# A change to a kernel

A Trainium2 kernel in Tile. Each change is traced through the code before it is run; then its result is given, and at the end why.

## The inputs

From the reference program:

~~~python
D_MODEL = 2048
BATCH = 1
SEQ = 256
DEPTH = 2
N_A_LAYERS = DEPTH // 2
N_B_LAYERS = DEPTH - N_A_LAYERS
SSM_GROUP = 16
SSM_GROUPS = D_MODEL // SSM_GROUP
SSM_STATE = 64
SCAN_CHUNK = 128
DT_MIN = 1e-3
DT_MAX = 1e-1
HEAD_DIM = 128
N_HEADS = D_MODEL // (2 * HEAD_DIM)
D_FF = 4 * D_MODEL
ROPE_THETA = 10000.0
Q_BLOCK = 128
EPS = 1e-6
LAMBDA_STD = 0.1
kernel_name = 's5_diffattn_yoco_hybrid'
_drawn_inputs = setup_inputs
def setup_inputs(seed: int = 0) -> dict:
    key = jax.random.key(seed)
    ks = jax.random.split(key, 32)
    f32 = jnp.float32
    D, G, N, P = D_MODEL, SSM_GROUPS, SSM_STATE, SSM_GROUP
    def nrm(k, shape, std):
        return jax.random.normal(k, shape, f32) * std
    def gain(k, shape):
        return 1.0 + 0.02 * jax.random.normal(k, shape, f32)
    n_idx = jnp.arange(N, dtype=f32)
    return {
        'x': jax.random.normal(ks[0], (BATCH, SEQ, D), f32),
        'mix_pre_g': gain(ks[1], (DEPTH, D)),
        'mix_post_g': gain(ks[2], (DEPTH, D)),
        'mlp_pre_g': gain(ks[3], (DEPTH, D)),
        'mlp_post_g': gain(ks[4], (DEPTH, D)),
        'ssm_w_in': nrm(ks[5], (N_A_LAYERS, D, D), D ** -0.5),
        'ssm_a_re': -0.5 + 0.01 * jax.random.normal(ks[6], (N_A_LAYERS, G, N), f32),
        'ssm_a_im': math.pi * n_idx + 0.01 * jax.random.normal(ks[7], (N_A_LAYERS, G, N), f32),
        'ssm_log_dt': jax.random.uniform(ks[8], (N_A_LAYERS, G), f32, math.log(DT_MIN), math.log(DT_MAX)),
        'ssm_b_re': nrm(ks[9], (N_A_LAYERS, G, N, P), (0.5 / P) ** 0.5),
        'ssm_b_im': nrm(ks[10], (N_A_LAYERS, G, N, P), (0.5 / P) ** 0.5),
        'ssm_c_re': nrm(ks[11], (N_A_LAYERS, G, P, N), (0.5 / N) ** 0.5),
        'ssm_c_im': nrm(ks[12], (N_A_LAYERS, G, P, N), (0.5 / N) ** 0.5),
        'ssm_d': nrm(ks[13], (N_A_LAYERS, D), 1.0),
        'ssm_w_glu': nrm(ks[14], (N_A_LAYERS, D, 2 * D), D ** -0.5),
        'kv_norm_g': gain(ks[15], (D,)),
        'w_kv': nrm(ks[16], (D, 2 * D), D ** -0.5),
        'attn_w_q': nrm(ks[17], (N_B_LAYERS, D, D), D ** -0.5),
        'lam_q1': nrm(ks[18], (N_B_LAYERS, HEAD_DIM), LAMBDA_STD),
        'lam_k1': nrm(ks[19], (N_B_LAYERS, HEAD_DIM), LAMBDA_STD),
        'lam_q2': nrm(ks[20], (N_B_LAYERS, HEAD_DIM), LAMBDA_STD),
        'lam_k2': nrm(ks[21], (N_B_LAYERS, HEAD_DIM), LAMBDA_STD),
        'attn_subln_g': gain(ks[22], (N_B_LAYERS, 2 * HEAD_DIM)),
        'attn_w_o': nrm(ks[23], (N_B_LAYERS, D, D), D ** -0.5),
        'mlp_w_up': nrm(ks[24], (DEPTH, D, D_FF), D ** -0.5),
        'mlp_w_down': nrm(ks[25], (DEPTH, D_FF, D), D_FF ** -0.5),
    }
def setup_inputs(seed=0):
    import zlib
    import numpy as np
    out = dict(_drawn_inputs(seed))
    spreads = {}
    factors = {'mix_pre_g': 3.195,
     'mix_post_g': 2.824,
     'mlp_pre_g': 3.263,
     'mlp_post_g': 3.559,
     'ssm_a_re': 8.0,
     'kv_norm_g': 4.644,
     'lam_k1': 8.0,
     'lam_q2': 8.0,
     'attn_subln_g': 6.137}
    for name, (base, spread) in spreads.items():
        noise = np.random.default_rng([zlib.crc32(name.encode()), seed]).standard_normal(out[name].shape)
        drawn = base * np.exp(spread * noise) if base else spread * noise
        out[name] = __import__('jax').numpy.asarray(drawn.astype(out[name].dtype))
    for name, factor in factors.items():
        out[name] = (out[name] * factor).astype(out[name].dtype)
    return out
~~~

## The kernel

This version passes the check below. Parts that the changes do not touch are left out, as marked.

~~~python
import math
from contextlib import ExitStack
import numpy as np
import concourse.bass as bass
import concourse.tile as tile
from concourse import mybir
from concourse.masks import make_identity
F32 = mybir.dt.float32
F32R = mybir.dt.float32r
I32 = mybir.dt.int32
AF = mybir.ActivationFunctionType
ALU = mybir.AluOpType
AX = mybir.AxisListType
PSUM = bass.MemoryType.PSUM
DRAM = bass.MemoryType.DRAM
MUL, ADD, SUB, MAX, MIN = ALU.mult, ALU.add, ALU.subtract, ALU.max, ALU.min
N32 = 20
FINE = 512
NFINE = 6
GRP = 4
NADD = 5
GRPK = 2
ORDER = "P0 W W W W P1 W W W W D0 P2 D1 P3 W W W W D2 P4 D3 P5 W W W W D4 P6 D5 P7 D6 D7"
P = 128
D = 2048
L = 256
NT = D // P
G = 128
NS = 64
SG = 16
NH = 8
HD = 128
EPS = 1e-6
ROUND = 12582912.0
LAMBDA_INIT = 0.8 - 0.6 * math.exp(-0.3)
(G_MIXPRE0, G_MIXPOST0, G_MLPPRE0, G_MLPPOST0, G_MIXPRE1, G_MIXPOST1, G_MLPPRE1, G_MLPPOST1, G_KV) = range(9)
def trunk(tc, io, stop=None):
    nc = tc.nc
    V, S, T, GP = nc.vector, nc.scalar, nc.tensor, nc.gpsimd
    DMA = nc.sync
    cnt = [0]
    def nm(s):
        cnt[0] += 1
        return f"{s}_{cnt[0]}"
    def bc(ap, axis, n):
        a = ap.unsqueeze(axis)
        sh = list(a.shape)
        sh[axis] = n
        return a.broadcast_to(sh)
    def dview(ap, offset, dims):
        return bass.AP(ap.tensor, ap.offset + offset, dims)
    ctx = ExitStack()
    def pool(name, **kw):
        return ctx.enter_context(tc.tile_pool(name=name, **kw))
    cons = pool("cons", bufs=1)
    pg = pool("pg", bufs=4, space=PSUM)
    pm = pool("pm", bufs=4, space=PSUM)
    def gbank():
        return pg.tile([P, 512], F32, name=nm("gb"), tag="g")
    def mbank():
        return pm.tile([P, 512], F32, name=nm("mb"), tag="m")
    ident = cons.tile([P, P], F32, name="ident")
    ones = cons.tile([P, P], F32, name="ones")
    gains = cons.tile([P, 9 * NT + 2], F32, name="gains")
    eps = cons.tile([P, 1], F32, name="eps")
    h = cons.tile([P, NT, L], F32, name="h")
    y = cons.tile([P, NT, L], F32, name="y")
    xa = cons.tile([P, NT // 2, 2 * L], F32R, name="xa")
    make_identity(nc, ident)
    V.memset(ones, 1.0)
    V.memset(eps, EPS)
    def gain(which, dt):
        return gains[:, which * NT + dt : which * NT + dt + 1]
    class Slots:
        def __init__(self):
            self.pools, self.n = {}, 0
        def set(self, name, p, k):
            if k:
                self.pools[name] = (p, k)
            else:
                self.pools.pop(name, None)
            self.n = 0
        def next(self):
            order = [p for p, k in self.pools.values() for _ in range(k)]
            self.n += 1
            return order[(self.n - 1) % len(order)]
    raws, splits = Slots(), Slots()
    raws.set("main", pool("wr", bufs=2), 2)
    fine = [0]
    pinned = []
    mark = [None, None]
    def pin(skip, n):
        pinned[:] = [()] * skip + [[i.ins for i in mark]] * n
    def chunk(dram, split=True):
        raw = raws.next().tile([P, 2048], F32, name=nm("raw"), tag="raw")
        DMA.dma_start(raw, dram)
        if not split:
            return raw
        p = splits.next()
        hi = p.tile([P, 2048], F32R, name=nm("whi"), tag="whi")
        lo = p.tile([P, 2048], F32R, name=nm("wlo"), tag="wlo")
        n = 2048
        if fine[0] > 0:
            fine[0] -= 1
            n = FINE
        with ExitStack() as es:
            pin = pinned.pop(0) if pinned else ()
            for i in pin:
                es.enter_context(tc.issue_after(i))
            for c in range(0, 2048, n):
                S.copy(hi[:, c : c + n], raw[:, c : c + n])
                V.tensor_tensor(lo[:, c : c + n], raw[:, c : c + n], hi[:, c : c + n].bitcast(F32), op=SUB)
        return hi, lo
    late = {}
    def tmp(tag, n=L, bufs=None, pool_=None):
        return (pool_ or late["small"]).tile([P, n], F32, name=nm(tag), tag=tag, bufs=bufs)
    class Moving:
        def __init__(self, a, b):
            self.p = (a, b)
        def both(self, kt):
            return self.p[kt // 8][:, kt % 8, :]
        def hi(self, kt):
            return self.p[kt // 8][:, kt % 8, 0:L]
        def lo(self, kt):
            return self.p[kt // 8][:, kt % 8, L : 2 * L]
    def split_to(dst, dt, src):
        mark[0] = S.copy(dst.hi(dt), src)
        mark[1] = V.tensor_tensor(dst.lo(dt), src, dst.hi(dt).bitcast(F32), op=SUB)
    def gemm_b(jobs, x, kts, group=1, tail=1):
        i = 0
        while i < len(jobs):
            n = group if i == 0 else 1
            cur = jobs[i : i + n]
            one = [i + j >= len(jobs) - tail for j in range(len(cur))]
            i += n
            ws = [j[0]() for j in cur]
            pss = [gbank() for _ in cur]
            nk = len(kts)
            for ki, kt in enumerate(kts):
                for (hi, lo, off), ps, o in zip(ws, pss, one):
                    c = slice(off + ki * P, off + ki * P + P)
                    f, l = ki == 0, ki == nk - 1
                    if o:
                        T.matmul(ps[:, 0:L], hi[:, c], x.hi(kt), start=f, stop=False)
                        T.matmul(ps[:, 0:L], hi[:, c], x.lo(kt), start=False, stop=False)
                        T.matmul(ps[:, 0:L], lo[:, c], x.hi(kt), start=False, stop=l)
                    else:
                        T.matmul(ps, hi[:, c], x.both(kt), start=f, stop=False)
                        T.matmul(ps[:, L : 2 * L], lo[:, c], x.hi(kt), start=False, stop=l)
            for j, ps, o in zip(cur, pss, one):
                j[1]((ps, None if o else cross(ps)))
    def added(acc, out, other=None):
        ps, cr = acc
        if cr is None and other is None:
            S.copy(out, ps[:, 0:L])
        elif cr is None:
            V.tensor_tensor(out, ps[:, 0:L], other, op=ADD)
        elif other is None:
            V.tensor_tensor(out, ps[:, 0:L], cr, op=ADD)
        else:
            V.tensor_tensor(out, other, cr, op=ADD)
            V.tensor_tensor(out, out, ps[:, 0:L], op=ADD)
    def gemm_f32(jobs, x, nk):
        for get, ev in jobs:
            w, off = get()
            ps = gbank()
            for kt in range(nk):
                T.matmul(ps[:, 0:L], w[:, off + kt * P : off + kt * P + P], x[:, kt, :], start=(kt == 0), stop=(kt == nk - 1))
            ev((ps, None))
    def cross(ps):
        cr = tmp("cr", bufs=2)
        S.copy(cr, ps[:, L : 2 * L])
        return cr
    class SumSq:
        def __init__(self):
            self.acc = self.last = None
        def add(self, src):
            if self.last is not None:
                if self.acc is None:
                    self.acc = self.last
                else:
                    if self.acc.name.startswith("ssq_"):
                        old, self.acc = self.acc, tmp("acc_ssq", bufs=1)
                    else:
                        old = self.acc
                    mark[1] = V.tensor_tensor(self.acc, old, self.last, op=ADD)
            self.last = tmp("ssq", bufs=4)
            mark[0] = S.activation(self.last, src, AF.Square)
        def mean_eps(self, n):
            ps = mbank()
            T.matmul(ps[:, 0:L], ones, self.acc, start=True, stop=False)
            T.matmul(ps[:, 0:L], ones, self.last, start=False, stop=True)
            return ps[:, 0:L], 1.0 / n
    class SumSqPE:
        def __init__(self):
            self.q, self.n = [], 0
            self.ps = mbank()
        def add(self, src):
            sq = tmp("ssq", bufs=4)
            S.activation(sq, src, AF.Square)
            self.q.append(sq)
            if len(self.q) == 4:
                for j, sq in enumerate(self.q):
                    T.matmul(self.ps[32 * j : 32 * j + 32, 0:L], ones[:, 0:32], sq, start=(self.n == 0), stop=(self.n == 3), tile_position=(0, 32 * j))
                self.q = []
                self.n += 1
        def mean_eps(self, n):
            s4 = tmp("n1", bufs=1, pool_=late["p"])
            S.copy(s4, self.ps[:, 0:L])
            ps = mbank()
            T.matmul(ps[:, 0:L], ones, s4, start=True, stop=True)
            return ps[:, 0:L], 1.0 / (32 * n)
    def rstd_of(sums):
        ps, scale = sums
        sd = tmp("n1", bufs=1, pool_=late["p"])
        S.activation(sd, ps, AF.Sqrt, bias=eps, scale=scale)
        r = tmp("rst", bufs=2, pool_=late["p"])
        V.reciprocal(r, sd)
        return r
    def rvar_of(sums):
        ps, scale = sums
        ms = tmp("n1", bufs=1, pool_=late["p"])
        V.tensor_scalar(ms, ps, scale, EPS, op0=MUL, op1=ADD)
        r = tmp("rst", bufs=2, pool_=late["p"])
        V.reciprocal(r, ms)
        return r
    def finish(gpost, r):
        banks = []
        for i in range(NADD):
            ps = mbank() if i < 2 else gbank()
            T.matmul(ps, ident, h[:, 2 * i : 2 * i + 2, :].rearrange("p j t -> p (j t)"), start=True, stop=False)
            banks.append(ps)
        for i in range(NT // 2):
            hv = h[:, 2 * i : 2 * i + 2, :]
            for dt in (2 * i, 2 * i + 1):
                V.scalar_tensor_tensor(y[:, dt, :], y[:, dt, :], gain(gpost, dt), r, op0=MUL, op1=MUL)
            yv = y[:, 2 * i : 2 * i + 2, :]
            if i >= len(banks):
                V.tensor_tensor(hv, hv, yv, op=ADD)
            else:
                T.matmul(banks[i], ident, yv.rearrange("p j t -> p (j t)"), start=False, stop=True)
                S.copy(hv, banks[i].rearrange("p (j t) -> p j t", t=L))
            DMA.dma_start(io["out"][2 * i * P : 2 * i * P + 2 * P, :].rearrange("(j p) t -> p j t", p=P), hv)
    def post_norm(ss, gpost, outs):
        fine[0] = NFINE
        r = rstd_of(ss.mean_eps(D))
        if outs is None:
            return finish(gpost, r)
        ss2 = SumSqPE()
        for dt in range(NT):
            t = tmp("t", bufs=2)
            V.scalar_tensor_tensor(t, y[:, dt, :], gain(gpost, dt), r, op0=MUL, op1=MUL)
            V.tensor_tensor(h[:, dt, :], h[:, dt, :], t, op=ADD)
            for dst, gpre in outs[:1]:
                pre(dst, dt, gpre)
            ss2.add(h[:, dt, :])
        return ss2
    def pre(dst, dt, gpre):
        S.activation(dst.hi(dt), h[:, dt, :], AF.Copy, scale=gain(gpre, dt))
        V.scalar_tensor_tensor(dst.lo(dt), h[:, dt, :], gain(gpre, dt), dst.hi(dt).bitcast(F32), op0=MUL, op1=SUB)
    def s5():
        right = ExitStack()
        def rp(name, **kw):
            return right.enter_context(tc.tile_pool(name=name, side="right", **kw))
        tb = rp("tb", bufs=1)
        dr = rp("dr", bufs=1, space=DRAM)
        rot_scr = dr.tile([P, 2, 64, 32], F32, name="rot_scr")
        T1 = tb.tile([P, 9, G], F32, name="T1")
        T2 = tb.tile([P, 9, G], F32, name="T2")
        rho_n = tb.tile([P, 64], F32, name="rho_n")
        AR = tb.tile([P, 8, G], F32, name="AR")
        AI = tb.tile([P, 8, G], F32, name="AI")
        dd = tb.tile([P, 32, 2, SG], F32, name="dd")
        sg = ExitStack()
        ps_ = sg.enter_context(tc.tile_pool(name="sg", bufs=1, side="right", reuse_waits="tile"))
        def st(n=NS, tag=None):
            return ps_.tile([P, n], F32, name=nm("st"), tag=tag or nm("stt"))
        are, aim, ldt = st(), st(), st(1)
        DMA.dma_start(ldt, io["log_dt"])
        DMA.dma_start(aim, io["a_im"])
        DMA.dma_start(are, io["a_re"])
        DMA.dma_start(gains, io["gains"])
        xg = h
        w_first = []
        for q in range(4):
            parts = 4 if q == 0 else 1
            if q < 2:
                w = raws.next().tile([P, 2048], F32, name=nm("raw"), tag="raw")
                w_first.append(w)
            for i in range(parts):
                n = 4 // parts
                k0 = 4 * q + n * i
                DMA.dma_start(xg[:, k0 : k0 + n, :], io["xP"][:, k0 * L : (k0 + n) * L].rearrange("p (k t) -> p k t", t=L))
                if q < 2:
                    c = slice(512 * n * i, 512 * n * (i + 1))
                    DMA.dma_start(w[:, c], io["w_in"][q][:, c])
            for dt in range(4 * q, 4 * q + 4):
                S.activation(xg[:, dt, :], xg[:, dt, :], AF.Copy, scale=gain(G_MIXPRE0, dt))
        def tt(o, a, b, op):
            V.tensor_tensor(o, a, b, op=op)
            return o
        def exp_acc(x, n):
            xc, t, kf, r, q, s = (st(n) for _ in range(6))
            V.tensor_scalar(xc, x, -87.0, 88.0, op0=MAX, op1=MIN)
            V.tensor_scalar(t, xc, 1.4426950408889634, ROUND + 127.0, op0=MUL, op1=ADD)
            V.tensor_scalar(kf, t, ROUND + 127.0, None, op0=SUB)
# ... lines 307 to 314 left out
        step = exp_acc(ldt, 1)
        lre = st()
        V.tensor_scalar(lre, are, -1e-4, None, op0=MIN)
        ex, th = st(), st()
        V.tensor_scalar(ex, lre, step, None, op0=MUL)
        V.tensor_scalar(th, aim, step, None, op0=MUL)
        mag = exp_acc(ex, NS)
        t, kf, r = st(), st(), st()
        V.tensor_scalar(t, th, 1.0 / (2 * math.pi), ROUND, op0=MUL, op1=ADD)
        V.tensor_scalar(kf, t, ROUND, None, op0=SUB)
# ... lines 325 to 329 left out
        V.tensor_scalar(r, r, 0.5, None, op0=MUL)
# ... lines 331 to 335 left out
        V.scalar_tensor_tensor(sn, sn, 1.0, r, op0=ADD, op1=MUL)
# ... lines 337 to 339 left out
        V.tensor_scalar(cs, cs, 1.0, None, op0=ADD)
# ... lines 341 to 343 left out
        V.scalar_tensor_tensor(ui, sn, 2.0, cs, op0=MUL, op1=MUL)
        pw = ps_.tile([P, 9, 2, NS], F32, name="pw")
# ... lines 346 to 349 left out
        sa = ps_.tile([P, 9, NS], F32, name="sa")
        sb = ps_.tile([P, 9, NS], F32, name="sb")
        def cmul(o_re, o_im, ar, ai, br, bi, n):
            a, b = sa[:, 0:n, :], sb[:, 0:n, :]
            tt(a, ar, br, MUL)
            tt(b, ai, bi, MUL)
            tt(o_re, a, b, SUB)
            tt(a, ar, bi, MUL)
            tt(b, ai, br, MUL)
            tt(o_im, a, b, ADD)
        for src, n in ((1, 1), (2, 2), (4, 4)):
# ... lines 361 to 365 left out
        nai = ps_.tile([P, 8, NS], F32, name="nai")
        V.tensor_scalar(nai, pw[:, 0:8, 1, :], -1.0, None, op0=MUL)
        par = ps_.tile([P, 8, 2, 2, NS], F32, name="par")
# ... lines 369 to 392 left out
        Bt = ps_.tile([P, 9, 3, NS], F32, name="Bt")
# ... lines 394 to 408 left out
        for k in range(3):
# ... lines 410 to 419 left out
            else:
                u8 = ps_.tile([P, 3, 2, NS], F32, name="u8")
# ... lines 422 to 425 left out
        ps = mbank()
        for i in range(3):
            T.transpose(ps[:, i * P : i * P + P], u8[:, i].rearrange("p r n -> p (r n)"), ident)
        up = ps_.tile([P, 5, 2, 64], F32, name="up")
        for hf in range(2):
            q = slice(64 * hf, 64 * hf + 64)
            v = ps[q, 0 : 3 * P].rearrange("p (i j h) -> p i j h", i=3, h=2)
            S.copy(up[q, 0, :, :], v[:, 0:2, :, hf])
            S.copy(rho_n[q, :], v[:, 2, :, hf])
        rot = ps_.tile([P, 2, 64, 32], F32, name="rot")
        ra = ps_.tile([P, 64, 16], F32, name="ra")
        rb = ps_.tile([P, 64, 16], F32, name="rb")
        V.memset(rot[:, 0, :, 0:1], 1.0)
        V.memset(rot[:, 1, :, 0:1], 0.0)
        for k in range(5):
            n = 1 << k
            Ur, Ui = up[:, k, 0, :], up[:, k, 1, :]
            if k < 4:
                s1, s2 = st(tag="sq1"), st(tag="sq2")
                tt(s1, Ur, Ur, MUL)
                tt(s2, Ui, Ui, MUL)
# ... lines 447 to 458 left out
        pat = ps_.tile([P, 2, SG], F32, name="pat")
        dskip = ps_.tile([P, 32, SG], F32, name="dskip")
        for j in range(4):
            o = 32 * j
            S.copy(pat[o : o + 32, 0, :], ident[o : o + 32, o + 16 : o + 32])
            S.copy(pat[o : o + 32, 1, :], ident[o : o + 32, o : o + 16])
            DMA.dma_start(dskip[o : o + 32], dview(io["d_skip"], j * SG, [[0, 32], [4 * SG, 32], [1, SG]]))
        V.tensor_tensor(dd, bc(dskip, 2, 2), bc(pat, 1, 32), op=MUL)
        sg.close()
        z32 = rp("z32", bufs=1).tile([P, 8, L], F32, name="z32")
        uns = ExitStack()
        un = uns.enter_context(tc.tile_pool(name="un", bufs=2, side="right", reuse_waits="tile"))
        rho_t = [un.tile([P, 2, 8, 32], F32, name=nm("rho"), tag=f"rho{i}", bufs=1) for i in range(2)]
        STt = [un.tile([P, 2, 2, 4, 32], F32, name=nm("STt"), tag=f"ST{i}", bufs=1) for i in range(2)]
        for i in range(2):
            V.memset(rho_t[i][:, :, :, 0:1], 0.0)
            V.memset(STt[i][:, :, :, :, 0:1], 0.0)
        Mt = [un.tile([P, 16, 8, SG], F32, name=nm("M"), tag=f"M{i}", bufs=1) for i in range(2)]
        E01 = [un.tile([P, 16, 3, SG], F32, name=nm("E01"), tag=f"E01{i}", bufs=1) for i in range(2)]
        for i in range(2):
            GP.memset(Mt[i], 0.0)
            GP.memset(E01[i][:, :, 0, :], 0.0)
        def ut(tag, shape, bufs=None):
            return un.tile([P] + list(shape), F32, name=nm(tag), tag=tag, bufs=bufs)
        us = {}
        z2 = Moving(xa, None)
        rstd_tok = tb.tile([P, 2], F32, name="rstd_tok")
        def token_stats():
            for e in range(2):
                xt = y[:, 8 * e : 8 * e + 8, :].rearrange("p a b -> p (a b)")
                DMA.dma_start(xt, io["x_tok"][:, e * D : e * D + D])
                S.activation(xt, xt, AF.Square, accum_out=rstd_tok[:, e : e + 1])
            V.tensor_scalar(rstd_tok, rstd_tok, 1.0 / D, EPS, op0=MUL, op1=ADD)
            S.activation(rstd_tok, rstd_tok, AF.Sqrt)
            V.reciprocal(rstd_tok, rstd_tok)
        def w_in_block(b):
            u = ut("u", [2, 512], bufs=1)
            pss = [gbank(), gbank()]
            for kq in range(4):
                w = w_first[kq] if b == 0 and kq < 2 else chunk(io["w_in"][b * 4 + kq], split=False)
                for k4 in range(4):
                    kt = 4 * kq + k4
# ... lines 501 to 507 left out
            for e in range(2):
                S.activation(u[:, e, :], pss[e], AF.Copy, scale=rstd_tok[:, e : e + 1])
            for q in range(2):
                V.transpose(Vb[:, 16 * q : 16 * q + 16, :], u[:, :, 256 * q : 256 * q + 256].rearrange("p e (g q) -> p g e q", q=SG))
            us[b] = Vb
            yield
        held = {}
        def prep(hh):
# ... lines 516 to 523 left out
            for jj in range(2):
# ... lines 525 to 532 left out
                E = ut("E", [8, P], bufs=3)
# ... lines 534 to 539 left out
                F = ut("F", [8, 9, SG], bufs=4)
# ... lines 541 to 554 left out
            M = Mt[par]
# ... lines 556 to 560 left out
        def data(hh):
            b, half = divmod(hh, 2)
            par = hh % 2
            Es, Fs, M = held.pop(hh)
            Vh = us[b][:, 16 * half : 16 * half + 16, :]
            pst = mbank()
            for jj in range(2):
                for g4 in range(4):
                    for ri in range(2):
                        for gh in range(2):
                            g = 2 * g4 + gh
                            o = (2 * jj + ri) * P + 32 * g4
                            T.matmul(pst[64 * gh : 64 * gh + 64, o : o + 32], Es[jj][:, g, 64 * ri : 64 * ri + 64],
                                Vh[:, 8 * jj + g, :], start=True, stop=True, tile_position=(0, 64 * gh))
            rt = ut("rt", [2, 8, 32], bufs=2)
            r0 = rot_scr[:, :, 8 * hh : 8 * hh + 8, :]
            nc.gpsimd.dma_start(rt, r0)
            cosT, sinT = (rt[:, i].rearrange("p (j g) c -> p j (g c)", j=2) for i in range(2))
            rho = rho_t[par]
            S.copy(rho[:, :, :, 1:32], bc(bc(rho_n[:, 8 * hh : 8 * hh + 8], 1, 2), 3, 31))
            t1 = ut("t1", [2, 2, P], bufs=1)
            t2 = ut("t2", [2, 2, P], bufs=1)
            pv = pst.rearrange("p (j r x) -> p j r x", j=2, r=2)
            V.tensor_tensor(t1, pv, bc(cosT, 2, 2), op=MUL)
            V.tensor_tensor(t2, pv, bc(sinT, 2, 2), op=MUL)
            zt_ = ut("z", [2, 2, P], bufs=1)
            V.tensor_tensor(zt_[:, 0], t1[:, :, 0, :], t2[:, :, 1, :], op=ADD)
            V.tensor_tensor(zt_[:, 1], t1[:, :, 1, :], t2[:, :, 0, :], op=SUB)
            zf = zt_.rearrange("p r j x -> p (r j x)")
            V.tensor_tensor_scan(zf, rho.rearrange("p r g c -> p (r g c)"), zf, 0.0, op0=MUL, op1=ADD)
            zv = zt_.rearrange("p r j x -> p j r x")
            V.tensor_tensor(t1, zv, bc(cosT, 2, 2), op=MUL)
            V.tensor_tensor(t2, zv, bc(sinT, 2, 2), op=MUL)
            ST = STt[par]
            t1v = t1.rearrange("p j r (g c) -> p j r g c", c=32)
            t2v = t2.rearrange("p j r (g c) -> p j r g c", c=32)
            for gh in range(2):
                q = slice(64 * gh, 64 * gh + 64)
                V.tensor_tensor(ST[0:64, :, gh, :, 1:32], t1v[q, :, 0, :, 0:31], t2v[q, :, 1, :, 0:31], op=SUB)
                V.tensor_tensor(ST[64:128, :, gh, :, 1:32], t1v[q, :, 1, :, 0:31], t2v[q, :, 0, :, 0:31], op=ADD)
            psy = mbank()
            for jj in range(2):
                for gh in range(2):
                    outs = [psy[32 * i : 32 * i + 32, (2 * jj + gh) * P : (2 * jj + gh) * P + P] for i in range(4)]
                    for g4 in range(4):
                        gl = 8 * jj + 2 * g4 + gh
                        T.matmul(outs[g4], Vh[:, gl, :], M[:, gl].rearrange("p t q -> p (t q)"), start=True, stop=False, tile_position=(0, 32 * g4))
                    for g4 in range(4):
                        f = Fs[jj][:, 2 * g4 + gh, 1:9, :].rearrange("p d q -> p (d q)")
                        T.matmul(outs[g4], ST[:, jj, gh, g4, :], f, start=False, stop=True, tile_position=(0, 32 * g4))
            yT = ut("yT", [2, 8, 32], bufs=1)
            for jj in range(2):
                V.transpose(yT[:, jj], psy[:, jj * 256 : jj * 256 + 256].rearrange("p (h t q) -> p t h q", h=2, q=SG))
            yf = yT.rearrange("p j t c -> p j (t c)")
            if hh < 4:
                S.activation(z32[:, 2 * hh : 2 * hh + 2, :], yf, AF.Gelu_apprx_tanh)
            else:
                S.activation(yf, yf, AF.Gelu_apprx_tanh)
                for jj in range(2):
                    split_to(z2, 2 * (hh - 4) + jj, yf[:, jj])
        acc_v, acc_g = y, h
        def glu_half(kh, ss):
            jobs = []
            for i in range(NT):
                box = {}
                def get(half, i=i, box=box):
                    if not box:
                        sp = kh == 1 or 2 * i >= N32
                        w = chunk(io["w_glu"][kh * NT + i], split=sp)
                        box["w"] = w if sp else (w,)
                    return box["w"] + (1024 * half,)
                def ev_first(ps, acc, i=i):
                    added(ps, acc[:, i, :])
                def ev_g(ps, i=i, box=box):
                    t = box["g"] = tmp("t", bufs=2)
                    added(ps, t, acc_g[:, i, :])
                    S.activation(t, t, AF.Sigmoid)
                    if i == NT - 1:
                        S.activation(rstd_tok[:, 0:1], t[:, 0:1], AF.Sqrt)
                def ev_v(ps, i=i, box=box):
                    t = tmp("t", bufs=2)
                    added(ps, t, acc_v[:, i, :])
                    o = y[:, i, :].rearrange("p (c t) -> p t c", t=8)
                    V.tensor_tensor(o, t.rearrange("p (t c) -> p t c", c=32), box["g"].rearrange("p (t c) -> p t c", c=32), op=MUL)
                    ss.add(y[:, i, :])
                    if i % 4 == 3:
                        q = i // 4
                        DMA.dma_start(h[:, 4 * q : 4 * q + 4, :], io["xN"][:, 4 * q * L : (4 * q + 4) * L].rearrange("p (k t) -> p k t", k=4))
                if kh == 0:
                    jobs.append((lambda f=get: f(0), lambda ps, f=ev_first: f(ps, acc_v)))
                    jobs.append((lambda f=get: f(1), lambda ps, f=ev_first: f(ps, acc_g)))
                else:
                    jobs.append((lambda f=get: f(1), ev_g))
                    jobs.append((lambda f=get: f(0), ev_v))
            if kh == 0:
                gemm_f32(jobs[:N32], z32, 8)
                raws.set("gx", gx, 2)
                splits.set("gx", gx, 2)
                for dt in range(8):
                    split_to(z1, dt, z32[:, dt, :])
                gemm_b(jobs[N32:], z1, list(range(8)))
            else:
                gemm_b(jobs, z2, list(range(8)), tail=6)
        from itertools import chain
        ws = chain(*(w_in_block(b) for b in range(4)))
        for o in ORDER.split():
            if o == "W":
                next(ws)
            elif o[0] == "P":
                prep(int(o[1]))
            else:
                data(int(o[1]))
        uns.close()
        late["small"] = pool("small", bufs=2)
        splits.set("main", pool("wa", bufs=2), 2)
        late["p"] = pool("late", bufs=2)
        late["xb"] = late["p"].tile([P, NT // 2, 2 * L], F32R, name="xb", bufs=1)
        z1 = Moving(late["xb"], None)
        gx = rp("gx", bufs=2, reuse_waits="tile")
        glu_half(0, None)
        ss = SumSq()
        glu_half(1, ss)
        raws.set("gx", None, 0)
        splits.set("gx", None, 0)
        right.close()
        return ss
    def mlp(layer, x, a, r2_of, ss_out, group):
        for f in range(4):
            jobs = []
            for i in range(NT):
                def get(i=i, f=f):
                    return chunk(io[f"w_up{layer}"][f * NT + i]) + (0,)
                def ev(ps, i=i):
                    t = tmp("t", bufs=2)
                    if ps[1] is None:
                        src = ps[0][:, 0:L]
                        V.scalar_tensor_tensor(t, src, 0.0, r2_of(), op0=MAX, op1=MUL)
                        V.scalar_tensor_tensor(t, src, 0.0, t, op0=MAX, op1=MUL)
                    else:
                        added(ps, t)
                        V.scalar_tensor_tensor(t, t, 0.0, t, op0=MAX, op1=MUL)
                        V.tensor_tensor(t, t, r2_of(), op=MUL)
                    split_to(a, i, t)
                jobs.append((get, ev))
            gemm_b(jobs, x, list(range(NT)), group=group if f == 0 else 1)
            pin(1, 1)
            jobs = []
            for i in range(NT):
                def get(i=i, f=f):
                    return chunk(io[f"w_down{layer}"][f * NT + i]) + (0,)
                def ev(ps, i=i, f=f):
                    added(ps, y[:, i, :], y[:, i, :] if f else None)
                    if f == 3:
                        ss_out.add(y[:, i, :])
                jobs.append((get, ev))
            fine[0] = max(fine[0], 6)
            gemm_b(jobs, a, list(range(NT)))
            if f == 3:
                pin(2, 1)
    class Rope:
        def __init__(self, ss):
            self.ss = ss
            self.t = late["p"].tile([P, 2, L], F32, name="rope", bufs=1)
            DMA.dma_start(self.t, io["rope"].rearrange("p (i t) -> p i t", i=2))
            self.tok = None
        def ready(self):
            if self.tok is None:
                r = rstd_of(self.ss.mean_eps(D))
                self.cs, self.sn = self.t[:, 0, :], self.t[:, 1, :]
                V.tensor_tensor(self.cs, self.cs, r, op=MUL)
                V.tensor_tensor(self.sn, self.sn, r, op=MUL)
                ps = mbank()
                for i in range(2):
                    T.transpose(ps[:, i * P : i * P + P], r[:, i * P : i * P + P], ident)
                self.tok = late["p"].tile([P, 2], F32, name="rtok", bufs=1)
                S.copy(self.tok, ps[:, 0 : 2 * P].rearrange("p (a b) -> p a b", b=P)[:, :, 0])
        def evac(self, acc, dst):
            self.ready()
            t = tmp("t", bufs=2)
            added(acc, t)
            m = tmp("t", bufs=2)
            V.tensor_tensor(m[0:64], t[64:128], self.sn[64:128], op=MUL)
            V.tensor_tensor(m[64:128], t[0:64], self.sn[0:64], op=MUL)
            V.tensor_tensor(t, t, self.cs, op=MUL)
            V.tensor_tensor(dst, t, m, op=ADD)
    def k_jobs(rope, kT):
        return [
            (lambda i=i: chunk(io["w_k"][i]) + (0,), lambda acc, i=i: rope.evac(acc, kT[:, i, :]))
            for i in range(NT)
        ]
    def attention(rope, kT, xkv, xq, o_s, pa):
        mask = pa.tile([P, P], F32, name="mask", bufs=1)
        lamv = pa.tile([P, 4, HD], F32, name="lamv", tag="osq", bufs=1)
        DMA.dma_start(mask, io["mask"])
        DMA.dma_start(lamv, dview(io["lamv"], 0, [[0, P], [HD, 4], [1, HD]]))
        d1 = pa.tile([P, 2], F32, name="d1", bufs=1)
        lp = pa.tile([P, 2, HD], F32, name="lp", tag="oo", bufs=2)
        V.tensor_tensor(lp, lamv[:, 0:2, :], lamv[:, 2:4, :], op=MUL)
        V.reduce_sum(d1, lp, axis=AX.X)
        S.activation(d1, d1, AF.Exp)
        lam = pa.tile([P, 1], F32, name="lam", bufs=1)
        V.scalar_tensor_tensor(lam, d1[:, 0:1], LAMBDA_INIT, d1[:, 1:2], op0=ADD, op1=SUB)
        gsub = pa.tile([P, 2], F32, name="gsub", bufs=1)
# ... lines 764 to 766 left out
        scale = HD ** -0.5
        qts, pTs = {}, {}
        pend = []
        def softmax(hd):
            pr = []
            for m in range(2):
# ... lines 773 to 777 left out
                if m == 0:
                    s = pTs[hd] = pa.tile([P, 3 * P], F32, name=nm("pT"), tag=f"pT{hd}", bufs=1)
# ... lines 780 to 800 left out
        def turn(hd, s1):
            pt = mbank()
            for i in range(3):
                T.transpose(pt[:, i * P : i * P + P], s1[:, i * P : i * P + P], ident)
            S.copy(s1, pt[:, 0 : 3 * P])
        def output(hd, v):
            pT = pTs[hd]
            po = mbank()
            for et in range(2):
                c = slice((hd % 2) * L + et * P, (hd % 2) * L + et * P + P)
                T.matmul(po[:, et * L : et * L + L], v[:, 0, c], pT[:, 0:L], start=True, stop=False)
                T.matmul(po[:, et * L + P : et * L + L], v[:, 1, c], pT[:, L : 3 * P], start=False, stop=True)
            sq = tmp("osq", n=512, bufs=1, pool_=pa)
            S.activation(sq, po, AF.Square)
            pn = mbank()
            for et in range(2):
                T.matmul(pn[:, 0:L], ones, sq[:, et * L : et * L + L], start=(et == 0), stop=(et == 1))
            rr = rstd_of((pn[:, 0:L], 1.0 / (2 * HD)))
            for et in range(2):
                oo = tmp("oo", bufs=2, pool_=pa)
                V.scalar_tensor_tensor(oo, po[:, et * L : et * L + L], gsub[:, et : et + 1], rr, op0=MUL, op1=MUL)
                split_to(o_s, 2 * hd + et, oo)
        jobs = []
        for i in range(NT):
            def ev(acc, i=i):
                qts[i] = tmp("qt", bufs=3, pool_=pa)
                while pend and i >= 2 * pend[0][0] + 5:
                    turn(*pend.pop(0))
                rope.evac(acc, qts[i])
                if i % 2 == 0 and i:
                    softmax(i // 2 - 1)
                if i == NT - 1:
                    softmax(NH - 1)
            jobs.append((lambda i=i: chunk(io["w_q"][i]) + (0,), ev))
        gemm_b(jobs, xq, list(range(NT)))
        while pend:
            turn(*pend.pop(0))
        for nb in range(4):
            pss = [gbank(), gbank()]
            for kq in range(4):
                hi, lo = chunk(io["w_v"][nb * 4 + kq])
                for k4 in range(4):
                    kt = 4 * kq + k4
                    c = slice(k4 * 512, k4 * 512 + 512)
                    for e in range(2):
                        xh = xkv.hi(kt)[:, e * P : e * P + P]
                        xl = xkv.lo(kt)[:, e * P : e * P + P]
                        T.matmul(pss[e], xh, hi[:, c], start=(kt == 0), stop=False)
                        T.matmul(pss[e], xh, lo[:, c], start=False, stop=False)
                        T.matmul(pss[e], xl, hi[:, c], start=False, stop=(kt == 15))
            v = pa.tile([P, 2, 512], F32, name=nm("v"), tag="v", bufs=2)
            for e in range(2):
                S.activation(v[:, e, :], pss[e], AF.Copy, scale=rope.tok[:, e : e + 1])
            for hd in (2 * nb, 2 * nb + 1):
                output(hd, v)
        ss_o = SumSq()
        jobs = []
        for i in range(NT):
            def ev(acc, i=i):
                added(acc, y[:, i, :])
                ss_o.add(y[:, i, :])
            jobs.append((lambda i=i: chunk(io["w_o"][i]) + (0,), ev))
        gemm_b(jobs, o_s, list(range(NT)), group=2)
        return ss_o
    def r2_maker(ss):
        box = {}
        def f():
            if "r" not in box:
                box["r"] = rvar_of(ss.mean_eps(D))
            return box["r"]
        return f
    def dump(ap2d):
        n = ap2d.shape[1]
        DMA.dma_start(io["out"][0:P, 0:n], ap2d)
    def dump3(t):
        for dt in range(NT):
            DMA.dma_start(io["out"][dt * P : dt * P + P, :], t[:, dt, :])
    ss = s5()
    if stop == "mix0":
        dump3(y)
        ctx.close()
        return
    big1 = Moving(xa, late["xb"])
    def open_big(name):
        st = ExitStack()
        p = st.enter_context(tc.tile_pool(name=name, bufs=1, side="right", reuse_waits="tile"))
        return st, Moving(*(p.tile([P, NT // 2, 2 * L], F32R, name=nm("x2")) for _ in range(2)))
    def with_extra(nb, name):
        st = ExitStack()
        splits.set("x", st.enter_context(tc.tile_pool(name=name, bufs=nb, side="right", reuse_waits="tile")), nb)
        st.callback(lambda: splits.set("x", None, 0))
        return st
    bs, big2 = open_big("big2a")
    ex = with_extra(3, "wb0")
    ss = post_norm(ss, G_MIXPOST0, [(big1, G_MLPPRE0)])
    if stop == "h1":
        dump3(h)
        ex.close()
        bs.close()
        ctx.close()
        return
    ss_m = SumSq()
    mlp(0, big1, big2, r2_maker(ss), ss_m, group=GRP)
    rope = Rope(None)
    rope.ss = post_norm(ss_m, G_MLPPOST0, [(big1, G_KV)])
    if stop == "h2":
        dump3(h)
        ex.close()
        bs.close()
        ctx.close()
        return
    kj = k_jobs(rope, y)
    gemm_b(kj[:5], big1, list(range(NT)), group=GRPK, tail=0)
    ex.close()
    bs.close()
    bs, big2 = open_big("big2b")
    ex = with_extra(1, "wb1")
    gemm_b(kj[5:], big1, list(range(NT)), tail=0)
    pa_st = ExitStack()
    pa = pa_st.enter_context(tc.tile_pool(name="pa", bufs=2, side="right", reuse_waits="tile"))
    ss = attention(rope, y, big1, big2, big2, pa)
    pa_st.close()
    ex.close()
    bs.close()
    bs, big2 = open_big("big2c")
    ex = with_extra(3, "wb2")
    ss = post_norm(ss, G_MIXPOST1, [(big1, G_MLPPRE1)])
    if stop == "h3":
        dump3(h)
        ex.close()
        bs.close()
        ctx.close()
        return
    ss_m = SumSq()
    mlp(1, big1, big2, r2_maker(ss), ss_m, group=GRP)
    post_norm(ss_m, G_MLPPOST1, None)
    ex.close()
    bs.close()
    ctx.close()
def lay_b(w, f=1):
    K, N = w.shape
    a = w.reshape(f, NT, P, N // P, P).transpose(0, 3, 2, 1, 4)
    return np.ascontiguousarray(a).reshape(f * (N // P), P, 2048)
def lay_a(w):
    N = w.shape[1]
    a = w.reshape(4, 4, P, N // 512, 512).transpose(3, 0, 2, 1, 4)
    return np.ascontiguousarray(a).reshape(N // 512 * 4, P, 2048)
def col(g):
    return g.reshape(-1, P).T
# ... lines 950 to 991 left out
def kernel(**inputs):
# ... lines 993 to 998 left out
    for name, a in lay.items():
        arrays[f"in_{name}_dram"] = a
        io[name] = nc.dram_tensor(f"in_{name}_dram", a.shape, mybir.dt.from_np(a.dtype), kind="ExternalInput").ap()
    io["out"] = nc.dram_tensor("out_0_dram", (D, L), F32, kind="ExternalOutput").ap()
# ... lines 1003 to 1007 left out
~~~

## The check

Each version is built for the chip and then run in the instruction-level simulator with its race detector on. The run must end, and the outputs must be finite and agree with the reference within bounds. A version can fail by a data race, a semaphore race, a deadlock, NaN or inf, wrong values, a read of memory that it has not written, or a refusal by the build. The simulator fills memory that was never written with NaN and refuses most reads of bytes that still belong to an earlier tile. Tile gives a tile its slot at its first write; tiles of one tag take their slots in the order in which the code first writes them, while other ready work may be reordered; a deadlock over slots is found when the kernel is built.

## Change 1, to the kernel above

~~~diff
--- before.py
+++ after.py
@@ -54,11 +54,12 @@
         return ctx.enter_context(tc.tile_pool(name=name, **kw))
     cons = pool("cons", bufs=1)
     pg = pool("pg", bufs=4, space=PSUM)
-    pm = pool("pm", bufs=4, space=PSUM)
+    pm_st = ExitStack()
+    banks = {"m": pm_st.enter_context(tc.tile_pool(name="pm", bufs=4, space=PSUM))}
     def gbank():
         return pg.tile([P, 512], F32, name=nm("gb"), tag="g")
     def mbank():
-        return pm.tile([P, 512], F32, name=nm("mb"), tag="m")
+        return banks["m"].tile([P, 512], F32, name=nm("mb"), tag="m")
     ident = cons.tile([P, P], F32, name="ident")
     ones = cons.tile([P, P], F32, name="ones")
     gains = cons.tile([P, 9 * NT + 2], F32, name="gains")
@@ -173,53 +174,88 @@
         return cr
     class SumSq:
         def __init__(self):
-            self.acc = self.last = None
-        def add(self, src):
-            if self.last is not None:
-                if self.acc is None:
-                    self.acc = self.last
-                else:
-                    if self.acc.name.startswith("ssq_"):
-                        old, self.acc = self.acc, tmp("acc_ssq", bufs=1)
-                    else:
-                        old = self.acc
-                    mark[1] = V.tensor_tensor(self.acc, old, self.last, op=ADD)
-            self.last = tmp("ssq", bufs=4)
-            mark[0] = S.activation(self.last, src, AF.Square)
+            self.n = 0
+        def add(self, i, src):
+            if self.n > 1:
+                mark[1] = V.tensor_tensor(self.acc, self.acc, self.last, op=ADD)
+            t = tmp("sq3" if self.n else "acc_sq", n=3 * L, bufs=1)[:, 0:L]
+            mark[0] = S.activation(t, src, AF.Square)
+            if self.n:
+                self.last = t
+            else:
+                self.acc = t
+            self.n += 1
         def mean_eps(self, n):
             ps = mbank()
             T.matmul(ps[:, 0:L], ones, self.acc, start=True, stop=False)
             T.matmul(ps[:, 0:L], ones, self.last, start=False, stop=True)
             return ps[:, 0:L], 1.0 / n
+    class Sums3:
+        def __init__(self, which):
+            self.g, self.n = which, 0
+        def add(self, i, src):
+            if self.n > 1:
+                mark[1] = V.tensor_tensor(self.acc, self.acc, self.last, op=ADD)
+            t = tmp("sq3" if self.n else "acc_sq", n=3 * L, bufs=1)
+            mark[0] = S.activation(t[:, 0:L], src, AF.Square)
+            S.activation(t[:, L : 2 * L], src, AF.Square, scale=gain(self.g, i))
+            V.scalar_tensor_tensor(t[:, 2 * L : 3 * L], src, gain(self.g, i), h[:, i, :], op0=MUL, op1=MUL)
+            if self.n:
+                self.last = t
+            else:
+                self.acc = t
+            self.n += 1
+        def mean_eps(self, n):
+            ps = mbank()
+            T.matmul(ps[:, 0:L], ones, self.acc[:, 0:L], start=True, stop=False)
+            T.matmul(ps[:, 0:L], ones, self.last[:, 0:L], start=False, stop=True)
+            self.ps = mbank()
+            T.matmul(self.ps, ones, self.acc[:, L : 3 * L], start=True, stop=False)
+            T.matmul(self.ps, ones, self.last[:, L : 3 * L], start=False, stop=True)
+            return ps[:, 0:L], 1.0 / n
+        def of_h(self, r):
+            t = tmp("t", bufs=2)
+            V.tensor_tensor(t, self.ps[:, 0:L], r, op=MUL)
+            V.scalar_tensor_tensor(t, self.ps[:, L : 2 * L], 2.0, t, op0=MUL, op1=ADD)
+            V.tensor_tensor(t, t, r, op=MUL)
+            V.tensor_tensor(late["hss"], late["hss"], t, op=ADD)
+            V.tensor_scalar(late["hss"], late["hss"], 0.0, None, op0=MAX)
+    class Known:
+        def mean_eps(self, n):
+            return late["hss"], 1.0 / n
     class SumSqPE:
         def __init__(self):
             self.q, self.n = [], 0
             self.ps = mbank()
         def add(self, src):
-            sq = tmp("ssq", bufs=4)
+            k = self.n % 3
+            if k == 0:
+                self.t = tmp("acc_sq" if self.n % 2 else "sq3", n=3 * L, bufs=1)
+            sq = self.t[:, k * L : k * L + L]
             S.activation(sq, src, AF.Square)
-            self.q.append(sq)
-            if len(self.q) == 4:
-                for j, sq in enumerate(self.q):
-                    T.matmul(self.ps[32 * j : 32 * j + 32, 0:L], ones[:, 0:32], sq, start=(self.n == 0), stop=(self.n == 3), tile_position=(0, 32 * j))
+            self.q.append((32 * k, sq, self.n))
+            self.n += 1
+            if k == 2 or self.n == NT:
+                for o, sq, i in self.q:
+                    T.matmul(self.ps[o : o + 32, 0:L], ones[:, 0:32], sq, start=(i < 3), stop=(i + 3 >= NT), tile_position=(0, o))
                 self.q = []
-                self.n += 1
         def mean_eps(self, n):
-            s4 = tmp("n1", bufs=1, pool_=late["p"])
-            S.copy(s4, self.ps[:, 0:L])
+            s4 = tmp("rst", bufs=2, pool_=late["p"])
+            S.copy(s4[0:96], self.ps[0:96, 0:L])
             ps = mbank()
-            T.matmul(ps[:, 0:L], ones, s4, start=True, stop=True)
-            return ps[:, 0:L], 1.0 / (32 * n)
+            T.matmul(ps[:, 0:L], ones[0:96, :], s4[0:96], start=True, stop=True)
+            S.mul(late["hss"], ps[:, 0:L], 1.0 / 32)
+            return late["hss"], 1.0 / n
     def rstd_of(sums):
         ps, scale = sums
-        sd = tmp("n1", bufs=1, pool_=late["p"])
+        sd = tmp("rst", bufs=2, pool_=late["p"])
         S.activation(sd, ps, AF.Sqrt, bias=eps, scale=scale)
         r = tmp("rst", bufs=2, pool_=late["p"])
         V.reciprocal(r, sd)
         return r
     def rvar_of(sums):
         ps, scale = sums
-        ms = tmp("n1", bufs=1, pool_=late["p"])
+        ms = tmp("rst", bufs=2, pool_=late["p"])
         V.tensor_scalar(ms, ps, scale, EPS, op0=MUL, op1=ADD)
         r = tmp("rst", bufs=2, pool_=late["p"])
         V.reciprocal(r, ms)
@@ -246,15 +282,18 @@
         r = rstd_of(ss.mean_eps(D))
         if outs is None:
             return finish(gpost, r)
-        ss2 = SumSqPE()
+        ss2 = None if isinstance(ss, Sums3) else SumSqPE()
         for dt in range(NT):
             t = tmp("t", bufs=2)
             V.scalar_tensor_tensor(t, y[:, dt, :], gain(gpost, dt), r, op0=MUL, op1=MUL)
             V.tensor_tensor(h[:, dt, :], h[:, dt, :], t, op=ADD)
             for dst, gpre in outs[:1]:
                 pre(dst, dt, gpre)
-            ss2.add(h[:, dt, :])
-        return ss2
+            if ss2:
+                ss2.add(h[:, dt, :])
+        if not ss2:
+            ss.of_h(r)
+        return ss2 or Known()
     def pre(dst, dt, gpre):
         S.activation(dst.hi(dt), h[:, dt, :], AF.Copy, scale=gain(gpre, dt))
         V.scalar_tensor_tensor(dst.lo(dt), h[:, dt, :], gain(gpre, dt), dst.hi(dt).bitcast(F32), op0=MUL, op1=SUB)
@@ -262,7 +301,11 @@
         right = ExitStack()
         def rp(name, **kw):
             return right.enter_context(tc.tile_pool(name=name, side="right", **kw))
-        tb = rp("tb", bufs=1)
+        zp = rp("z32", bufs=1)
+        z32 = zp.tile([P, 8, L], F32, name="z32")
+        rstd_tok = zp.tile([P, 2], F32, name="rstd_tok")
+        tbs = ExitStack()
+        tb = tbs.enter_context(tc.tile_pool(name="tb", bufs=1, side="right", reuse_waits="tile"))
         dr = rp("dr", bufs=1, space=DRAM)
         rot_scr = dr.tile([P, 2, 64, 32], F32, name="rot_scr")
         T1 = tb.tile([P, 9, G], F32, name="T1")
@@ -465,7 +508,6 @@
             DMA.dma_start(dskip[o : o + 32], dview(io["d_skip"], j * SG, [[0, 32], [4 * SG, 32], [1, SG]]))
         V.tensor_tensor(dd, bc(dskip, 2, 2), bc(pat, 1, 32), op=MUL)
         sg.close()
-        z32 = rp("z32", bufs=1).tile([P, 8, L], F32, name="z32")
         uns = ExitStack()
         un = uns.enter_context(tc.tile_pool(name="un", bufs=2, side="right", reuse_waits="tile"))
         rho_t = [un.tile([P, 2, 8, 32], F32, name=nm("rho"), tag=f"rho{i}", bufs=1) for i in range(2)]
@@ -482,7 +524,6 @@
             return un.tile([P] + list(shape), F32, name=nm(tag), tag=tag, bufs=bufs)
         us = {}
         z2 = Moving(xa, None)
-        rstd_tok = tb.tile([P, 2], F32, name="rstd_tok")
         def token_stats():
             for e in range(2):
                 xt = y[:, 8 * e : 8 * e + 8, :].rearrange("p a b -> p (a b)")
@@ -642,7 +683,7 @@
                     added(ps, t, acc_v[:, i, :])
                     o = y[:, i, :].rearrange("p (c t) -> p t c", t=8)
                     V.tensor_tensor(o, t.rearrange("p (t c) -> p t c", c=32), box["g"].rearrange("p (t c) -> p t c", c=32), op=MUL)
-                    ss.add(y[:, i, :])
+                    ss.add(i, y[:, i, :])
                     if i % 4 == 3:
                         q = i // 4
                         DMA.dma_start(h[:, 4 * q : 4 * q + 4, :], io["xN"][:, 4 * q * L : (4 * q + 4) * L].rearrange("p (k t) -> p k t", k=4))
@@ -671,6 +712,7 @@
             else:
                 data(int(o[1]))
         uns.close()
+        tbs.close()
         late["small"] = pool("small", bufs=2)
         splits.set("main", pool("wa", bufs=2), 2)
         late["p"] = pool("late", bufs=2)
@@ -711,7 +753,7 @@
                 def ev(ps, i=i, f=f):
                     added(ps, y[:, i, :], y[:, i, :] if f else None)
                     if f == 3:
-                        ss_out.add(y[:, i, :])
+                        ss_out.add(i, y[:, i, :])
                 jobs.append((get, ev))
             fine[0] = max(fine[0], 6)
             gemm_b(jobs, a, list(range(NT)))
@@ -853,12 +895,12 @@
                 S.activation(v[:, e, :], pss[e], AF.Copy, scale=rope.tok[:, e : e + 1])
             for hd in (2 * nb, 2 * nb + 1):
                 output(hd, v)
-        ss_o = SumSq()
+        ss_o = Sums3(G_MIXPOST1)
         jobs = []
         for i in range(NT):
             def ev(acc, i=i):
                 added(acc, y[:, i, :])
-                ss_o.add(y[:, i, :])
+                ss_o.add(i, y[:, i, :])
             jobs.append((lambda i=i: chunk(io["w_o"][i]) + (0,), ev))
         gemm_b(jobs, o_s, list(range(NT)), group=2)
         return ss_o
@@ -881,6 +923,9 @@
         ctx.close()
         return
     big1 = Moving(xa, late["xb"])
+    pm_st.close()
+    banks["m"] = pool("pm2", bufs=3, space=PSUM)
+    late["hss"] = pool("ph", bufs=1, space=PSUM).tile([P, L], F32, name="hss")
     def open_big(name):
         st = ExitStack()
         p = st.enter_context(tc.tile_pool(name=name, bufs=1, side="right", reuse_waits="tile"))
@@ -899,7 +944,7 @@
         bs.close()
         ctx.close()
         return
-    ss_m = SumSq()
+    ss_m = Sums3(G_MLPPOST0)
     mlp(0, big1, big2, r2_maker(ss), ss_m, group=GRP)
     rope = Rope(None)
     rope.ss = post_norm(ss_m, G_MLPPOST0, [(big1, G_KV)])
~~~

### Trace

1. The diff in order.
- PSUM pool `pm` (4 banks) gets its own stack, and `mbank()` goes through `banks["m"]`.
- `SumSq` is rewritten over tags `acc_sq` and `sq3` (768 floats, bufs=1 each).
- `Sums3` is new: three sums per tile, and an update of `late["hss"]`. `Known` returns `hss`.
- `SumSqPE` uses three column groups, K=96 in its second matmul, and writes `hss`.
- `rstd_of` and `rvar_of` move their scratch from `n1` to `rst`.
- `post_norm` skips the squares when given `Sums3` and calls `of_h`.
- In `s5`, `z32` and `rstd_tok` move into a pool opened first; `tb` gets its own stack, closed after `uns`.
- `add` gains an index at three call sites; `Sums3` serves attention and MLP 0.
- After `s5`, `pm` closes, then `pm2` (3 banks) and `ph` (1 bank) open.

2. PSUM count. Before: `pg` 4 + `pm` 4 = 8 banks. After: 4 + 3 + 1 = 8; `hss` is [P,256] F32, padded to one bank. Does any `pm` tile live past `pm_st.close()`? In `s5` the takers printed are `ps`, `pst` and `psy`, each read before `s5` returns. The `ss` it returns holds only SBUF tiles, and its `mean_eps` calls `mbank()` later, when `banks["m"]` is `pm2`. `pm` was opened after `pg`, so it is on top of the PSUM pools.

3. Do three banks suffice where four served? `post_norm` after `s5`: the mean bank, then `SumSqPE.ps`, then the final `ps`; at most two or three are live, and the mean bank is freed by the Sqrt read. `Sums3.mean_eps`: `ps` and `self.ps`, two; nothing else takes one before `of_h`. `output`: `po` lives across `pn`, then both are released by instructions emitted before the next head. `rope.ready` takes one, since `Known` takes none. `finish`: mean bank plus two, and the mean bank is read before. `turn`: one. `softmax` lines are partly left out, so its simultaneous banks cannot be counted; its printed frame shows nothing needing four.

4. `SumSq` slots. add 0 fills `acc_sq`. add 1 fills `sq3`. add 2 first emits acc += last, then takes `sq3` again; that slot's only reader was just emitted, so the write waits for it and proceeds. At add 15 the sum holds items 0 to 14, and `last` is item 15. `mean_eps` adds both by two matmuls into one bank, start then stop. Nothing is dropped. `mark[0]` and `mark[1]` are both still set to earlier instructions, so `pin` edges point backwards in program order.

5. `SumSqPE` by hand. n=0,1,2: `sq3`, k=0,1,2, flush at k==2 with offsets 0, 32, 64, start true. n=3: 3 % 2 = 1, so `acc_sq`. n=6 `sq3`, n=9 `acc_sq`, n=12 `sq3`, n=15 `acc_sq`. Stop is `i + 3 >= 16`, i.e. i = 13, 14, 15, whose k are 1, 2, 0: exactly the last in each column group. After n=15 `self.n` is 16 and the single entry flushes. Do the starts clear each other? Each group writes its own 32-partition quadrant, and the Trainium skill's PSUM page says `first_mm` clears per bank and written quadrants. Is quadrant 3, never written, read? `S.copy(s4[0:96], self.ps[0:96, 0:L])` and the matmul with `ones[0:96, :]` both stop at 96. Each group has 32 equal rows, so the sum is 32 times too large and `1.0 / 32` corrects it.

6. Old `acc_sq`/`sq3` holders at that point: the `SumSq` of `s5`, whose last readers are the `mean_eps` matmuls at the top of `post_norm`, before `SumSqPE.add`. No cycle.

7. The `rst` ring with two slots. post_norm: sd A, r B. MLP 0: s4 A, ms B (waits for r's last use in the loop, emitted earlier), r2 A (s4's matmul precedes). Next post_norm: sd B, r A, waiting for r2's last use in MLP 0, emitted earlier. Rope: sd B, r A, after `of_h` read r. Heads alternate sd B, rr A. MLP 1: post_norm sd B, r A; ms B; r2 A. No held tile needs a third slot.

8. `Sums3` values. Columns 0:L hold y², L:2L hold (g·y)² since ACTIVATE applies scale before the function, 2L:3L hold g·y·h. All 768 columns are written before the V add reads them. With r: new h = h + g·y·r, so Σ grows by r(r·Σ(gy)² + 2Σgyh). `of_h` computes exactly that. Which h is read? In MLP 0 f==3, h is the value after the first post_norm; in `w_o`, the value after the second; neither is updated until the following loop. The gain indices match the `gpost` passed later. The moving width L:3L is 512, one bank.

9. Who writes `hss` before `of_h` adds to it? `r2_of()` runs in every `ev` of the up projection, and its first call is `SumSqPE.mean_eps`, which does `S.mul(late["hss"], ...)`. That precedes the MLP 0 `post_norm`. Later readers `Known` follow `of_h`. MLP 1's sums use plain `SumSq` and `finish`, so no further update is needed.

10. Engine legality. The V ops in `of_h` each take at most one PSUM tensor as input: `self.ps` or `hss`, with `t` or `r` in SBUF; fp32 writes to PSUM are allowed for VectorE and ScalarE. ScalarE and VectorE accesses of `hss` are ordered by tile dependencies. Could cancellation upset the value? Fp32 sums of 2048 terms carry small relative error, and clamping at 0 plus `eps` prevents NaN.

11. SBUF. `small`: 4 × 1024 + 1024 = 5120 out, 2 × 3072 = 6144 in; `late` loses `n1`, 1024. Net zero, so later phases are unchanged. During `sg`, `z32` adds 8192: the printed tiles give cons about 50.8 KB, `wr` 16 KB, `tb` 21 KB, `sg` about 56 KB plus small and unseen ones, about 152 KB with `z32`, against ≈208 KiB. The `un` phase already carried `z32`.

12. Early close of `tb`. After `uns.close()`, glu reads `z32`, y, h and xa, and writes `rstd_tok` (`z32` and `rstd_tok` are both in `zp`, closed with `right`); T1, AR, AI, dd and `rho_n` have no printed reader there. Closing order un, tb is last-in first-out on the right side.

13. Weighing. No fault was found. The riskiest new access is the in-place running `hss`; it is closed by the `S.mul` reached from the first `r2_of()`. What remains open is `softmax` on three banks and unseen `sg` tiles. A pass is forecast.

Verdict before the run: it passes the check (chance of passing: 83 in 100).

### Result

The version passed the check.

## Why change 1 passed

A near version deadlocked:

~~~text
DeadlockException: Deadlock detected!
Tile raw_631_4261 (needed by I-4262, InstDMACopy from kernel.py::97) is waiting for a slot of tag 'raw' of pool 'wb0r' (bufs=2); all of that tag's slots are held by raw_601_3973, raw_606_4025.
Tile acc_sq_431_2914 (needed by I-2915, InstTensorTensor from kernel.py::182) is waiting for a slot of tag 'acc_sq' of pool 'small' (bufs=1); all of that tag's slots are held by acc_sq_421_2859.
Tile sq3_442_2972 (needed by I-2973, InstActivation from kernel.py::184) is waiting for a slot of tag 'sq3' of pool 'small' (bufs=2); all of that tag's slots are held by sq3_422_2861, sq3_432_2916.
[cut]
~~~

From that version to this one (the hunks that bear on the fault; 8 others are left out):

~~~diff
--- before.py
+++ after.py
@@ -173,14 +175,15 @@
     class SumSq:
         def __init__(self):
-            self.acc = self.last = None
+            self.n = 0
         def add(self, i, src):
-            if self.last is not None:
-                if self.acc is None:
-                    self.acc = self.last
-                else:
-                    old, self.acc = self.acc, tmp("acc_sq", n=3 * L, bufs=1)[:, 0:L]
-                    mark[1] = V.tensor_tensor(self.acc, old, self.last, op=ADD)
-            self.last = tmp("sq3", n=3 * L, bufs=2)[:, 0:L]
-            mark[0] = S.activation(self.last, src, AF.Square)
+            if self.n > 1:
+                mark[1] = V.tensor_tensor(self.acc, self.acc, self.last, op=ADD)
+            t = tmp("sq3" if self.n else "acc_sq", n=3 * L, bufs=1)[:, 0:L]
+            mark[0] = S.activation(t, src, AF.Square)
+            if self.n:
+                self.last = t
+            else:
+                self.acc = t
+            self.n += 1
         def mean_eps(self, n):
             ps = mbank()
@@ -190,17 +193,17 @@
     class Sums3:
         def __init__(self, which):
-            self.g = which
-            self.acc = self.last = None
+            self.g, self.n = which, 0
         def add(self, i, src):
-            if self.last is not None:
-                if self.acc is None:
-                    self.acc = self.last
-                else:
-                    old, self.acc = self.acc, tmp("acc_sq", n=3 * L, bufs=1)
-                    V.tensor_tensor(self.acc, old, self.last, op=ADD)
-            t = self.last = tmp("sq3", n=3 * L, bufs=2)
-            S.activation(t[:, 0:L], src, AF.Square)
+            if self.n > 1:
+                mark[1] = V.tensor_tensor(self.acc, self.acc, self.last, op=ADD)
+            t = tmp("sq3" if self.n else "acc_sq", n=3 * L, bufs=1)
+            mark[0] = S.activation(t[:, 0:L], src, AF.Square)
             S.activation(t[:, L : 2 * L], src, AF.Square, scale=gain(self.g, i))
             V.scalar_tensor_tensor(t[:, 2 * L : 3 * L], src, gain(self.g, i), h[:, i, :], op0=MUL, op1=MUL)
+            if self.n:
+                self.last = t
+            else:
+                self.acc = t
+            self.n += 1
         def mean_eps(self, n):
             ps = mbank()
@@ -930,9 +933,6 @@
     def with_extra(nb, name):
         st = ExitStack()
-        p = st.enter_context(tc.tile_pool(name=name, bufs=nb, side="right", reuse_waits="tile"))
-        splits.set("x", p, nb)
-        if nb > 1:
-            raws.set("x", st.enter_context(tc.tile_pool(name=name + "r", bufs=2, side="right", reuse_waits="tile")), 2)
-        st.callback(lambda: (splits.set("x", None, 0), raws.set("x", None, 0)))
+        splits.set("x", st.enter_context(tc.tile_pool(name=name, bufs=nb, side="right", reuse_waits="tile")), nb)
+        st.callback(lambda: splits.set("x", None, 0))
         return st
     bs, big2 = open_big("big2a")
~~~

The change could most easily have broken in the running sum, because `acc_sq` and `sq3` each have one slot. Tile gives a tile its slot at its first write, and a slot comes free only after the last reader of its old tile.

In `SumSq` and `Sums3`, `acc_sq` is requested once per sum, at n = 0. Later adds run `V.tensor_tensor(self.acc, self.acc, self.last, op=ADD)` in place. That line is emitted before the next `sq3` request, so the only reader of the old `sq3` waits on nothing later.

The near version requested a fresh `acc_sq` with bufs=1 at every add from the third on, and from the fourth on `old` sat in that slot. The message shows it: acc_sq_431, needed by I-2915, an InstTensorTensor, waits for acc_sq_421. By the code, that instruction also reads acc_sq_421, so it waits for itself. It should also have read sq3_422, so the sq3_442 wait, with sq3_422 and sq3_432 held, follows from it. The raw_631 wait in `wb0r` is likely downstream.

The starting kernel also makes its accumulator with bufs=1, but `if self.acc.name.startswith("ssq_"):` limits that to one request per sum. The rule comes from the stated slot behaviour and the message. The deadlock arose at build, so no program reached a chip.

The trace in hindsight. The forecast was right. Step 4 decided it: `acc_sq` is filled once, the sum is updated in place, and the reader of `sq3` is emitted before the slot is requested again. Step 5 closes the three-group sum: its last items 13, 14 and 15 fall on k = 1, 2 and 0, and 96 rows give 32 times the total. Step 11 recounts: 5120 + 1024 bytes leave and 6144 enter.



Step 3 left `softmax` on three banks open and step 11 the unseen `sg` tiles; the pass settles both for this build and simulator run. Step 12 rested on printed readers only, and no stale read of the closed `tb` tiles was reported.

To carry over. When an accumulator's tag is cut to one slot, check whether each update writes in place or requests a new tile of that tag while the same instruction reads the old one; the second form waits on itself.
